# Gated block joining an mLSTM branch and a short convolution

A Trainium2 kernel in Tile, and a series of changes to it. Each change is traced through the code, then its result is given.

The weights are cut into the 1024-column units of `UNITS`, which sync DMAs load into `raw` tiles; for each unit ScalarE copies the tile into `wh`, or `keepH` for the last eight, and VectorE writes the remainder to `wl` or `keepL`. Pieces of `w_ada` are interleaved with the units in `stream`, and `ada_piece` reduces them on VectorE to the output gate and to the shift and scale that produce the normalised input `hH`, one k-block at a time. TensorE accumulates every projection in PSUM, and the mLSTM, whose decay weights are exponentials of gate sums minus a running maximum, runs as `fillers` between the matmuls. The loop over `UNITS` fixes the order of the instructions: `advance(n + HD)` prepares the weights two units ahead, and rotating buffers with the dependencies recorded between instructions hold back each reuse. The output stage keeps the last four k-steps of `w_out` on chip so that the second half of the tokens can finish after the first.

## The reference

~~~python
import jax, jax.numpy as jnp
from jax import lax
import numpy as np
D_MODEL = 2048
BATCH = 1
SEQ = 256
DEPTH = 1
MLSTM_HEADS = 8
MLSTM_QK_DIM = 128
MLSTM_V_DIM = 256
MLSTM_QK_WIDTH = MLSTM_HEADS * MLSTM_QK_DIM
MLSTM_V_WIDTH = MLSTM_HEADS * MLSTM_V_DIM
CHUNK = 64
CONV_WIDTH = D_MODEL
CONV_GROUPS = 16
CONV_K = 3
EPS = 1e-6
SPLIT_WIDTHS = (
    MLSTM_QK_WIDTH, MLSTM_QK_WIDTH,
    MLSTM_V_WIDTH, MLSTM_V_WIDTH, MLSTM_V_WIDTH,
    MLSTM_HEADS, MLSTM_HEADS,
    CONV_WIDTH, CONV_WIDTH, CONV_WIDTH, CONV_WIDTH,
    D_MODEL, D_MODEL,
)
IN_WIDTH = sum(SPLIT_WIDTHS)
kernel_name = "hybrid_mlstm_shortconv_gated_block"
def _split_offsets():
    offs, acc = [], 0
    for w in SPLIT_WIDTHS:
        offs.append(acc)
        acc += w
    return offs
def rms_norm(x, w):
    xf = x.astype(jnp.float32)
    y = xf * lax.rsqrt(jnp.mean(xf * xf, axis=-1, keepdims=True) + EPS)
    return (y * w.astype(jnp.float32)).astype(x.dtype)
def mlstm_chunkwise(q, k, v, i_pre, f_pre):
    f32 = jnp.float32
    bsz, s, h, dk = q.shape
    dv = v.shape[-1]
    nc = s // CHUNK
    def to_chunks(t):
        t = t.astype(f32).reshape((bsz, nc, CHUNK, h) + t.shape[3:])
        return jnp.moveaxis(t, (1, 3), (0, 2))
    qc = to_chunks(q) * (dk ** -0.5)
    kc = to_chunks(k)
    vc = to_chunks(v)
    log_i = to_chunks(i_pre)
    log_f = to_chunks(jax.nn.log_sigmoid(f_pre.astype(f32)))
    causal = jnp.tril(jnp.ones((CHUNK, CHUNK), dtype=bool))
    def step(carry, inp):
        c_state, n_state, m_state = carry
        qb, kb, vb, li, lf = inp
        b = jnp.cumsum(lf, axis=-1)
        g = b[..., -1]
        d_intra = b[..., :, None] - b[..., None, :] + li[..., None, :]
        d_intra = jnp.where(causal, d_intra, -jnp.inf)
        d_inter = b + m_state[..., None]
        m_row = jnp.maximum(d_inter, jnp.max(d_intra, axis=-1))
        w_intra = jnp.exp(d_intra - m_row[..., None])
        w_inter = jnp.exp(d_inter - m_row)
        scores = jnp.einsum('bhld,bhsd->bhls', qb, kb) * w_intra
        num = jnp.einsum('bhls,bhsv->bhlv', scores, vb) \
            + w_inter[..., None] * jnp.einsum('bhld,bhdv->bhlv', qb, c_state)
        den = jnp.sum(scores, axis=-1) + w_inter * jnp.einsum('bhld,bhd->bhl', qb, n_state)
        h_out = num / jnp.maximum(jnp.abs(den), jnp.exp(-m_row))[..., None]
        d_state = g[..., None] - b + li
        m_new = jnp.maximum(g + m_state, jnp.max(d_state, axis=-1))
        ws = jnp.exp(d_state - m_new[..., None])
        keep = jnp.exp(g + m_state - m_new)
        c_new = keep[..., None, None] * c_state + jnp.einsum('bhs,bhsd,bhsv->bhdv', ws, kb, vb)
        n_new = keep[..., None] * n_state + jnp.einsum('bhs,bhsd->bhd', ws, kb)
        return (c_new, n_new, m_new), h_out
    init = (jnp.zeros((bsz, h, dk, dv), f32), jnp.zeros((bsz, h, dk), f32), jnp.zeros((bsz, h), f32))
    _, hs = lax.scan(step, init, (qc, kc, vc, log_i, log_f))
    hs = jnp.moveaxis(hs, (0, 2), (1, 3))
    return hs.reshape(bsz, s, h, dv)
def causal_depthwise_conv(u, w):
    ch = u.shape[-1]
    return lax.conv_general_dilated(
        u, w[:, None, :].astype(u.dtype), window_strides=(1,), padding=[(CONV_K - 1, 0)],
        dimension_numbers=('NWC', 'WIO', 'NWC'), feature_group_count=ch)
def setup_inputs(seed: int = 0) -> dict:
    key = jax.random.key(seed)
    ks = jax.random.split(key, 16)
    d = D_MODEL
    nrm = jax.random.normal
    x = nrm(ks[0], (BATCH, SEQ, d), jnp.float32)
    c = nrm(ks[1], (BATCH, d), jnp.float32)
    norm1_w = 1.0 + 0.05 * nrm(ks[2], (DEPTH, d), jnp.float32)
    w_ada = 0.3 * d ** -0.5 * nrm(ks[3], (DEPTH, d, 3 * d), jnp.float32)
    b_ada = 0.02 * nrm(ks[4], (DEPTH, 3 * d), jnp.float32)
    w_in = d ** -0.5 * nrm(ks[5], (DEPTH, d, IN_WIDTH), jnp.float32)
    b_in = 0.02 * nrm(ks[6], (DEPTH, IN_WIDTH), jnp.float32)
    offs = _split_offsets()
    f_off = offs[6]
    b_in = b_in.at[:, f_off:f_off + MLSTM_HEADS].add(jnp.linspace(3.0, 6.0, MLSTM_HEADS, dtype=jnp.float32))
    conv_w = CONV_K ** -0.5 * nrm(ks[7], (DEPTH, CONV_K, CONV_WIDTH), jnp.float32)
    headnorm_w = 1.0 + 0.05 * nrm(ks[8], (DEPTH, MLSTM_V_WIDTH), jnp.float32)
    w_proj_a = MLSTM_V_WIDTH ** -0.5 * nrm(ks[9], (DEPTH, MLSTM_V_WIDTH, d), jnp.float32)
    w_proj_b = CONV_WIDTH ** -0.5 * nrm(ks[10], (DEPTH, CONV_WIDTH, d), jnp.float32)
    w_out = d ** -0.5 * nrm(ks[11], (DEPTH, d, d), jnp.float32)
    normf_w = 1.0 + 0.05 * nrm(ks[12], (d,), jnp.float32)
    return {"x": x, "c": c, "norm1_w": norm1_w, "w_ada": w_ada, "b_ada": b_ada,
            "w_in": w_in, "b_in": b_in, "conv_w": conv_w, "headnorm_w": headnorm_w,
            "w_proj_a": w_proj_a, "w_proj_b": w_proj_b, "w_out": w_out, "normf_w": normf_w}
def reference(x, c, norm1_w, w_ada, b_ada, w_in, b_in, conv_w, headnorm_w,
              w_proj_a, w_proj_b, w_out, normf_w):
    bsz, s, d = x.shape
    offs = _split_offsets()
    split_points = offs[1:]
    c_act = jax.nn.silu(c)
    for l in range(DEPTH):
        mod = c_act @ w_ada[l] + b_ada[l]
        shift, scale, gate = jnp.split(mod, 3, axis=-1)
        h = rms_norm(x, norm1_w[l]) * (1.0 + scale[:, None, :]) + shift[:, None, :]
        proj = h @ w_in[l] + b_in[l]
        (q, k, v, o, z_a, i_pre, f_pre, u, b_gate, c_gate, z_b, g_a, g_b) = \
            jnp.split(proj, split_points, axis=-1)
        h_a = mlstm_chunkwise(
            q.reshape(bsz, s, MLSTM_HEADS, MLSTM_QK_DIM),
            k.reshape(bsz, s, MLSTM_HEADS, MLSTM_QK_DIM),
            v.reshape(bsz, s, MLSTM_HEADS, MLSTM_V_DIM),
            i_pre, f_pre)
        h_a = jax.nn.sigmoid(o.astype(jnp.float32)).reshape(bsz, s, MLSTM_HEADS, MLSTM_V_DIM) * h_a
        h_a = rms_norm(h_a, headnorm_w[l].reshape(MLSTM_HEADS, MLSTM_V_DIM))
        h_a = h_a.reshape(bsz, s, MLSTM_V_WIDTH).astype(x.dtype) * jax.nn.silu(z_a)
        y_a = h_a @ w_proj_a[l]
        h_b = b_gate * causal_depthwise_conv(c_gate * u, conv_w[l])
        y_b = (h_b * jax.nn.silu(z_b)) @ w_proj_b[l]
        merged = jax.nn.sigmoid(g_a) * y_a + jax.nn.sigmoid(g_b) * y_b
        x = x + gate[:, None, :] * (merged @ w_out[l])
    return rms_norm(x, normf_w)
_drawn_inputs = setup_inputs
def setup_inputs(seed=0):
    import zlib
    import numpy as np
    out = dict(_drawn_inputs(seed))
    spreads = {}
    factors = {'norm1_w': 5.51, 'b_ada': 4.959, 'headnorm_w': 200.0}
    for name, (base, spread) in spreads.items():
        noise = np.random.default_rng([zlib.crc32(name.encode()), seed]).standard_normal(out[name].shape)
        drawn = base * np.exp(spread * noise) if base else spread * noise
        out[name] = __import__('jax').numpy.asarray(drawn.astype(out[name].dtype))
    for name, factor in factors.items():
        out[name] = (out[name] * factor).astype(out[name].dtype)
    return out
~~~

## The kernel

This version passes the check below.

~~~python
from collections import deque
from contextlib import ExitStack
import concourse.bass as bass
import concourse.tile as tile
from concourse import mybir
from concourse._compat import with_exitstack
F32 = mybir.dt.float32
F32R = mybir.dt.float32
AF = mybir.ActivationFunctionType
ALU = mybir.AluOpType
PSUM = bass.MemoryType.PSUM
S, D, NH, DK, DV = 256, 2048, 8, 128, 256
EPS = 1e-6
OFF = {"qk": 0, "v": 2048, "o": 4096, "z": 6144, "if": 8192, "u": 8208, "B": 10256, "C": 12304,
       "zb": 14352, "gA": 16400, "gB": 18448}
COLS = ["n1", "b_shift", "b_scale", "b_gate", "qk", "gA", "gB", "u", "B", "C", "zb", "cw0", "cw1", "cw2"]
COL = {n: 16 * i for i, n in enumerate(COLS)}
NCOL = 16 * len(COLS) + 1
ROWS = ["c", "v", "o", "z", "hn", "nf"]
SEGMENTS = [("qk", 0, 2), ("v", 0, 4), ("o", 0, 6), ("z", 0, 9), ("gA", 0, 16),
            ("qk", 2, 16), ("v", 4, 16), ("o", 6, 16), ("z", 9, 16)]
FEATURE = ("qk", "gA")
KEEP = 4
def units():
    for grp, k0, k1 in SEGMENTS:
        for k in range(k0, k1):
            for half in range(2):
                yield ("outer", grp, k, half)
    for i in range(2):
        yield ("if", "if", i, 0)
    for j in range(4):
        for i in range(8):
            yield ("inner", "gB", j, i)
    for j in range(4):
        for grp in ("u", "C", "B", "zb"):
            for i in range(8):
                yield ("inner", grp, j, i)
    for j in range(4):
        for grp in ("yA", "yB"):
            for i in range(8):
                yield ("inner", grp, j, i)
    for k in range(16):
        for half in range(2):
            yield ("out", "out", k, half)
UNITS = list(units())
@with_exitstack
def body(ctx: ExitStack, tc: tile.TileContext, wu, wa, xT_d, x_d, cols_d, rows_d, out_d):
    nc = tc.nc
    act, dve, pool, pe, sync = nc.scalar, nc.vector, nc.gpsimd, nc.tensor, nc.sync
    slots = ctx.enter_context(tc.tile_pool(name="slots", bufs=1))
    wp = ctx.enter_context(tc.tile_pool(name="wp", bufs=1))
    ps = ctx.enter_context(tc.tile_pool(name="ps", bufs=2, space=PSUM))
    ctx.enter_context(tc.manual_schedule())
    RAW, AB, HL, HD = 6, 4, 3, 2
    def slot(tag, shape, name, dt=F32):
        return slots.tile(shape, dt, name=name, tag=tag)
    def psum(tag, name):
        return ps.tile([128, 2, 512], F32, name=name, tag=tag)
    def bcast_row(name, lo=0, n=D):
        return bass.AP(tensor=rows_d.tensor, offset=rows_d.offset + ROWS.index(name) * D + lo, ap=[[0, 128], [1, n]])
    cols = slot("cols", [128, NCOL], "cols")
    ident = slot("ident", [128, 128], "ident")
    ones = slot("ones", [128, 128], "ones")
    eps_c = slot("eps", [128, 1], "eps_c")
    dummy = slot("dummy", [128, 1], "dummy")
    def col(name, i, n=1):
        return cols[:, COL[name] + i:COL[name] + i + n]
    c_b = slot("cb", [128, D], "c_b")
    xT = slot("s2", [128, 16, S], "xT")
    sync.dma_start(c_b, bcast_row("c"))
    sync.dma_start(cols, cols_d)
    for i in range(4):
        sync.dma_start(xT[:, 4 * i:4 * i + 4, :], xT_d[:, 4 * i:4 * i + 4, :])
    dve.memset(ones, 1.0)
    dve.memset(eps_c, EPS)
    dve.memset(dummy, 1.0)
    pool.affine_select(ident, ones, pattern=[[-1, 128]], compare_op=ALU.is_equal, fill=0.0, base=0,
                       channel_multiplier=1)
    NU = len(UNITS)
    pieces = [(part, k, half) for k in range(16) for part in (1, 0) for half in range(2)]
    pieces += [(2, k, half) for k in range(16) for half in range(2)]
    stream = []
    nxt = 0
    due = 4.0
    for u in range(NU):
        while nxt < len(pieces) and nxt < due:
            stream.append(("a", nxt))
            nxt += 1
        stream.append(("w", u))
        due += 1.6 if u < 2 else 0.86
    raw, head, rest, ada = {}, {}, {}, {}
    state = {"issued": 0, "done": 0, "w": 0, "a": 0}
    def issue():
        while state["issued"] < len(stream):
            what, n = stream[state["issued"]]
            if what == "w":
                if n >= state["w"] + RAW:
                    return
                raw[n] = wp.tile([128, 1024], F32, name=f"raw{n}", tag="raw", bufs=RAW)
                sync.dma_start(raw[n], wu[n])
            else:
                if n >= state["a"] + AB:
                    return
                ada[n] = wp.tile([128, 1024], F32, name=f"ada{n}", tag="ada", bufs=AB)
                part, k, half = pieces[n]
                sync.dma_start(ada[n], wa[part, k, half])
            state["issued"] += 1
    issue()
    act.activation(c_b, c_b, AF.Silu)
    act.activation(dummy, dummy, AF.Sqrt)
    ssq = psum("g", "ssq")
    for k in range(16):
        sq = wp.tile([128, S], F32, name=f"sq{k}", tag="t1k", bufs=3)
        act.activation(sq, xT[:, k, :], AF.Square)
        pe.matmul(ssq[:, 0, :S], lhsT=ones, rhs=sq, start=(k == 0), stop=(k == 15))
    rstd_b = slot("rstd", [128, S], "rstd_b")
    act.activation(rstd_b, ssq[:, 0, :S], AF.Sqrt, bias=eps_c, scale=1.0 / D)
    dve.reciprocal(rstd_b, rstd_b)
    for k in range(16):
        pool.tensor_tensor(xT[:, k, :], xT[:, k, :], rstd_b, op=ALU.mult)
    bs1 = slot("bs1", [128, 16], "bs1")
    dve.tensor_scalar(bs1, cols[:, COL["b_scale"]:COL["b_scale"] + 16], 1.0, None, op0=ALU.add)
    hH = slot("s0", [128, 16, S], "hH", F32R)
    hL = slot("s1", [128, 16, S], "hL", F32R)
    acc = slot("acc", [128, 3, 16, 2], "acc")
    ab = slot("ab", [128, 2, 16], "ab")
    gate = slot("gate", [128, 16], "gate")
    def ada_piece(n):
        part, k, half = pieces[n]
        t = ada.pop(n)
        dve.scalar_tensor_tensor(t, t, 1.0, c_b[:, half * 1024:half * 1024 + 1024], op0=ALU.mult, op1=ALU.mult,
                                 accum_out=acc[:, part, k, half:half + 1])
        if part == 0 and half == 1:
            a, b = ab[:, 0, k:k + 1], ab[:, 1, k:k + 1]
            dve.scalar_tensor_tensor(a, acc[:, 1, k, 0:1], bs1[:, k:k + 1], acc[:, 1, k, 1:2], op0=ALU.add, op1=ALU.add)
            dve.tensor_tensor(a, a, col("n1", k), op=ALU.mult)
            dve.scalar_tensor_tensor(b, acc[:, 0, k, 0:1], col("b_shift", k), acc[:, 0, k, 1:2], op0=ALU.add, op1=ALU.add)
            act.activation(hH[:, k, :], xT[:, k, :], AF.Identity, bias=b, scale=a)
            hk = wp.tile([128, S], F32, name=f"h{k}", tag="t1k", bufs=3)
            act.activation(hk, xT[:, k, :], AF.Identity, bias=b, scale=a)
            dve.tensor_tensor(hL[:, k, :], hk, hH[:, k, :].bitcast(F32), op=ALU.subtract)
        if n == len(pieces) - 1:
            dve.tensor_tensor(gate, acc[:, 2, :, 0], acc[:, 2, :, 1], op=ALU.add)
            dve.tensor_tensor(gate, gate, cols[:, COL["b_gate"]:COL["b_gate"] + 16], op=ALU.add)
    keepH, keepL = {}, {}
    def split(n):
        kind, grp, k, half = UNITS[n]
        if kind == "out" and k >= 16 - KEEP:
            i = (k - (16 - KEEP)) * 2 + half
            h, l = keepH[i], keepL[i]
        else:
            h = wp.tile([128, 1024], F32R, name=f"wh{n}", tag="wh", bufs=HL)
            l = wp.tile([128, 1024], F32R, name=f"wl{n}", tag="wl", bufs=HL)
        r = raw.pop(n)
        act.activation(h, r, AF.Copy)
        dve.tensor_tensor(l, r, h.bitcast(F32), op=ALU.subtract)
        head[n], rest[n] = h, l
    def advance(upto):
        while state["done"] < len(stream):
            what, n = stream[state["done"]]
            if what == "w":
                if n > upto:
                    return
                split(n)
                state["w"] = n + 1
            else:
                ada_piece(n)
                state["a"] = n + 1
            state["done"] += 1
            issue()
    def mm_feature(tiles, w, j, sH, sL, k, first, last):
        wH, wL = w
        nb = 4 * len(tiles)
        for b in range(nb):
            o = tiles[b // 4].rearrange("p a (b n) -> p (a b) n", b=2)[:, b % 4, :]
            c = slice(j + 128 * b, j + 128 * b + 128)
            pe.matmul(o, lhsT=wH[:, c], rhs=sH[:, k, :], start=first and b % 2 == 0, stop=last and b % 2 == 1, skip_group_check=True)
    def mm_token(o, w, c0, aH, aL, k, t, first, last, banks=(0, 1)):
        wH, wL = w
        ts = slice(128 * t, 128 * t + 128)
        for a, ww, st, en in ((aH, wH, first, last),):
            for b in banks:
                pe.matmul(o[:, b, :], lhsT=a[:, k, ts], rhs=ww[:, c0 + 512 * b:c0 + 512 * b + 512], start=st, stop=en,
                          skip_group_check=True)
    fillers = deque()
    def run_fillers(n):
        for _ in range(min(n, len(fillers))):
            fillers.popleft()()
    dest = {}
    visits = {}
    def outer_begin(grp):
        if grp not in dest:
            tag = {"qk": "s3", "v": "s4", "o": "s5", "z": "s6", "gA": "s7"}[grp]
            if grp == "v":
                dest[grp] = slot(tag, [128, 2, NH, DV + 1], "v_ext")
                dve.memset(dest[grp][:, :, :, DV:DV + 1], 1.0)
            elif grp in FEATURE:
                dest[grp] = slot(tag, [128, 16, S], grp)
            else:
                dest[grp] = slot(tag, [128, 2, D], grp)
        visits[grp] = visits.get(grp, 0) + 1
    def outer_evac(grp, half, tiles):
        d = dest[grp]
        for i, p in enumerate(tiles):
            if grp in FEATURE:
                b0 = half * 8 + 4 * i
                pv = p.rearrange("p a (b n) -> p (a b) n", b=2)
                if visits[grp] == 1:
                    for b in range(4):
                        act.activation(d[:, b0 + b, :], pv[:, b, :], AF.Identity, bias=col(grp, b0 + b))
                else:
                    dve.tensor_tensor(d[:, b0:b0 + 4, :], pv, d[:, b0:b0 + 4, :], op=ALU.add)
            else:
                if grp == "v":
                    dd = d[:, i, 4 * half:4 * half + 4, :DV]
                    pv = p.rearrange("p a (b n) -> p (a b) n", b=2)
                else:
                    dd = d[:, i, half * 1024:half * 1024 + 1024]
                    pv = p.rearrange("p a n -> p (a n)")
                if visits[grp] == 1:
                    act.activation(dd, pv, AF.Copy)
                else:
                    dve.tensor_tensor(dd, pv, dd, op=ALU.add)
    def add_bias(grp):
        d = dest[grp]
        for half in range(2):
            bc = slot("bc", [128, 1024], f"bias_{grp}{half}")
            sync.dma_start(bc, bcast_row(grp, half * 1024, 1024))
            for i in range(2):
                if grp == "v":
                    dd = d[:, i, 4 * half:4 * half + 4, :DV]
                    bb = bc.rearrange("p (h n) -> p h n", h=4)
                else:
                    dd, bb = d[:, i, half * 1024:half * 1024 + 1024], bc
                pool.tensor_tensor(dd, dd, bb, op=ALU.add)
    def activate(d, func):
        def part(i):
            return lambda: act.activation(d[:, i], d[:, i], func)
        return [part(i) for i in range(d.shape[1])]
    def outer_after(grp, last_visit):
        if not last_visit:
            if grp not in FEATURE:
                add_bias(grp)
            return
        d = dest[grp]
        if grp == "o":
            dv = d.rearrange("p t (a n) -> p (t a) n", a=2)
            fillers.extend(activate(dv, AF.Sigmoid))
        elif grp == "gA":
            dv = d.rearrange("p (a b) n -> p a (b n)", b=4)
            fillers.extend(activate(dv, AF.Sigmoid))
        elif grp == "z":
            dv = d.rearrange("p t (a n) -> p (t a) n", a=2)
            fillers.extend(activate(dv, AF.Silu))
            def headnorm(half):
                def go():
                    bc = slot("bc", [128, 1024], f"hn{half}")
                    sync.dma_start(bc, bcast_row("hn", half * 1024, 1024))
                    for i in range(2):
                        dd = d[:, i, half * 1024:half * 1024 + 1024]
                        pool.tensor_tensor(dd, dd, bc, op=ALU.mult)
                return go
            fillers.extend([headnorm(0), headnorm(1)])
    ml = {}
    def gates_rows(pif):
        R = slot("cb", [NH, 8, S], "gate_rows")
        ml["R"] = R
        act.activation(R[:, 0, :], pif[0:NH, 0, :S], AF.Identity, bias=cols[0:NH, NCOL - 1:NCOL])
        act.activation(R[:, 1, :], pif[32:32 + NH, 0, :S], AF.Identity, bias=cols[32:32 + NH, NCOL - 1:NCOL])
    def gates_math():
        R = ml["R"]
        r = [R[:, i, :] for i in range(8)]
        def one():
            dve.tensor_scalar(r[2], r[1], -1.0, None, op0=ALU.mult)
            dve.tensor_tensor(r[3], r[1], r[2], op=ALU.max)
            act.activation(r[3], r[3], AF.Exp, scale=-1.0)
        def two():
            dve.tensor_scalar(r[4], r[3], 1.0, None, op0=ALU.add)
            act.activation(r[5], r[4], AF.Ln)
            dve.tensor_scalar(r[6], r[4], -1.0, None, op0=ALU.add)
            dve.tensor_tensor(r[6], r[3], r[6], op=ALU.subtract)
            dve.reciprocal(r[7], r[4])
        def three():
            dve.tensor_tensor(r[6], r[6], r[7], op=ALU.mult)
            dve.tensor_tensor(r[5], r[5], r[6], op=ALU.add)
            dve.scalar_tensor_tensor(r[1], r[1], 0.0, r[5], op0=ALU.min, op1=ALU.subtract)
            dve.memset(r[2], 0.0)
            dve.tensor_tensor_scan(r[3], r[1], r[2], 0.0, op0=ALU.add, op1=ALU.add)
        def four():
            dve.tensor_tensor(r[0], r[0], r[3], op=ALU.subtract)
            dve.tensor_tensor_scan(r[4], r[0], r[0], 0.0, op0=ALU.max, op1=ALU.max)
            dve.tensor_scalar(r[5], r[4], -1.0, None, op0=ALU.mult)
            dve.scalar_tensor_tensor(r[6], r[3], -1.0, r[4], op0=ALU.mult, op1=ALU.subtract)
        return [one, two, three, four]
    def gates_cols():
        R = ml["R"]
        pt = psum("a", "gates_t")
        for t in range(2):
            ts = slice(128 * t, 128 * t + 128)
            pe.transpose(pt[:, 0, t * 8:t * 8 + 8], R[:, 0, ts], ident[0:NH, 0:NH])
            pe.transpose(pt[:, 0, 16 + t * 8:24 + t * 8], R[:, 6, ts], ident[0:NH, 0:NH])
        gc = slot("gcols", [128, 2, 2, NH], "gcols")
        ml["a"], ml["enm"] = gc[:, 0], gc[:, 1]
        act.activation(gc[:, 0].rearrange("p t h -> p (t h)"), pt[:, 0, 0:16], AF.Copy)
        act.activation(gc[:, 1].rearrange("p t h -> p (t h)"), pt[:, 0, 16:32], AF.Exp)
        ml["ss"] = slot("ss", [128, 2, NH], "ss")
    def stage_a(h):
        qk = dest["qk"]
        p = psum("a", f"sc{h}")
        q, k = qk[:, h, :], qk[:, NH + h, :]
        pe.matmul(p[:, 0, 0:256], lhsT=k[:, 0:128], rhs=q, start=True, stop=False, skip_group_check=True)
        pe.matmul(p[:, 0, 256:384], lhsT=k[:, 128:256], rhs=q[:, 128:256], start=False, stop=True, skip_group_check=True)
        pe.matmul(p[:, 1, 0:256], lhsT=ident[0:NH, h:h + 1].to_broadcast([NH, 128]), rhs=ml["R"][:, 5, :],
                  start=True, stop=True)
        ml["p", h] = p
    def stage_b(h):
        p = ml.pop(("p", h))
        d = wp.tile([128, 3, 128], F32, name=f"d{h}", tag="dmat", bufs=3)
        df = d.rearrange("p a n -> p (a n)")
        for lo, hi, t in ((0, 256, 0), (256, 384, 1)):
            dve.tensor_scalar(df[:, lo:hi], p[:, 1, 128 * t:256], ml["a"][:, t, h:h + 1], 0.0, op0=ALU.add, op1=ALU.min)
        act.activation(df, df, AF.Exp)
        pool.affine_select(d[:, 0:3:2, :], d[:, 0:3:2, :], pattern=[[0, 2], [1, 128]], compare_op=ALU.is_ge,
                           fill=0.0, base=0, channel_multiplier=-1)
        dve.scalar_tensor_tensor(df, p[:, 0, 0:384], DK ** -0.5, df, op0=ALU.mult, op1=ALU.mult)
        ml["d", h] = d
    def stage_c(h):
        d = ml.pop(("d", h))
        v = dest["v"]
        p = psum("a", f"num{h}")
        n = DV + 1
        pe.matmul(p[:, 0, :n], lhsT=d[:, 0, :], rhs=v[:, 0, h, :], start=True, stop=True)
        pe.matmul(p[:, 1, :n], lhsT=d[:, 1, :], rhs=v[:, 0, h, :], start=True, stop=False)
        pe.matmul(p[:, 1, :n], lhsT=d[:, 2, :], rhs=v[:, 1, h, :], start=False, stop=True)
        ml["n", h] = p
    def stage_d(h):
        p = ml.pop(("n", h))
        o = dest["o"]
        dn = wp.tile([128, 2, 1], F32, name=f"dn{h}", tag="dn", bufs=2)
        den = p[:, :, DV:DV + 1]
        act.activation(dn, den, AF.Abs)
        dve.tensor_tensor(dn, dn, ml["enm"][:, :, h:h + 1], op=ALU.max)
        dve.reciprocal(dn, dn)
        for t in range(2):
            ov = o[:, t, h * DV:h * DV + DV]
            dve.scalar_tensor_tensor(ov, p[:, t, :DV], dn[:, t, :], ov, op0=ALU.mult, op1=ALU.mult)
            junk = wp.tile([128, S], F32, name=f"junk{h}{t}", tag="t1k", bufs=3)
            act.activation(junk, ov, AF.Square, accum_out=ml["ss"][:, t, h:h + 1])
    def stage_e():
        ss = ml["ss"]
        act.activation(ss, ss, AF.Sqrt, bias=eps_c, scale=1.0 / DV)
        dve.reciprocal(ss, ss)
    def stage_y(h):
        o, z, ss = dest["o"], dest["z"], ml["ss"]
        for t in range(2):
            c = slice(h * DV, h * DV + DV)
            dve.scalar_tensor_tensor(o[:, t, c], o[:, t, c], ss[:, t, h:h + 1], z[:, t, c], op0=ALU.mult, op1=ALU.mult)
    def stage_t(i):
        o = dest["o"]
        if i == 0:
            ml["haH"] = slot("s3", [128, 16, S], "haH", F32R)
            ml["haL"] = slot("s4", [128, 16, S], "haL", F32R)
        p = psum("a", f"yt{i}")
        pv = p.rearrange("p a (b n) -> p (a b) n", b=2)
        for b in range(4):
            for t in range(2):
                kb = 4 * i + b
                pe.transpose(pv[:, b, 128 * t:128 * t + 128], o[:, t, 128 * kb:128 * kb + 128], ident)
        hh, ll = ml["haH"][:, 4 * i:4 * i + 4, :], ml["haL"][:, 4 * i:4 * i + 4, :]
        act.activation(hh, pv, AF.Copy)
        dve.tensor_tensor(ll, pv, hh.bitcast(F32), op=ALU.subtract)
        if i == 3:
            ml["x"] = slot("s5", [128, 2, D], "x_res")
            sync.dma_start(ml["x"], x_d.rearrange("(t p) d -> p t d", p=128))
    def queue_mlstm():
        n = NH
        fillers.extend(gates_math())
        fillers.append(gates_cols)
        for i in range(n + 3):
            def step(i=i):
                if 0 <= i - 3 < n:
                    stage_d(i - 3)
                if 0 <= i - 2 < n:
                    stage_c(i - 2)
                if 0 <= i - 1 < n:
                    stage_b(i - 1)
                if i < n:
                    stage_a(i)
            fillers.append(step)
        fillers.append(stage_e)
        for h in range(NH):
            fillers.append(lambda h=h: stage_y(h))
        for i in range(4):
            fillers.append(lambda i=i: stage_t(i))
    hb = {}
    def operands(grp):
        if grp == "yA":
            return ml["haH"], ml["haL"]
        if grp == "yB":
            return hb["H"], hb["L"]
        return hH, hL
    def inner_evac(grp, j, p):
        pv = p.rearrange("p a (b n) -> p (a b) n", b=2)
        blocks = [4 * j + b for b in range(4)]
        js = slice(4 * j, 4 * j + 4)
        if grp == "gB":
            g = wp.tile([128, 4, S], F32, name=f"gB{j}", tag="ada", bufs=AB)
            hb["g", j] = g
            for b in range(4):
                act.activation(g[:, b, :], pv[:, b, :], AF.Identity, bias=col("gB", blocks[b]))
        elif grp == "u":
            if j == 0:
                hb["cv"] = slot("cb", [128, 2, 4, S], "conv_tmp")
            u = hb["cv"][:, 0]
            for b in range(4):
                act.activation(u[:, b, :], pv[:, b, :], AF.Identity, bias=col("u", blocks[b]))
        elif grp == "C":
            cu = slot("bc", [128, 4, S + 2], f"cu{j}")
            u, y = hb["cv"][:, 0], hb["cv"][:, 1]
            pool.memset(cu[:, :, 0:2], 0.0)
            for b in range(4):
                dve.scalar_tensor_tensor(cu[:, b, 2:], pv[:, b, :], col("C", blocks[b]), u[:, b, :],
                                         op0=ALU.add, op1=ALU.mult)
            def conv(b):
                def go():
                    dve.tensor_scalar(y[:, b, :], cu[:, b, 0:S], col("cw0", blocks[b]), None, op0=ALU.mult)
                    dve.scalar_tensor_tensor(y[:, b, :], cu[:, b, 1:S + 1], col("cw1", blocks[b]), y[:, b, :],
                                             op0=ALU.mult, op1=ALU.add)
                    dve.scalar_tensor_tensor(y[:, b, :], cu[:, b, 2:S + 2], col("cw2", blocks[b]), y[:, b, :],
                                             op0=ALU.mult, op1=ALU.add)
                return go
            fillers.extend([conv(b) for b in range(4)])
        elif grp == "B":
            y = hb["cv"][:, 1]
            for b in range(4):
                dve.scalar_tensor_tensor(y[:, b, :], pv[:, b, :], col("B", blocks[b]), y[:, b, :],
                                         op0=ALU.add, op1=ALU.mult)
        elif grp == "zb":
            sz, y = hb["cv"][:, 0], hb["cv"][:, 1]
            for b in range(4):
                act.activation(sz[:, b, :], pv[:, b, :], AF.Silu, bias=col("zb", blocks[b]))
            if j == 0:
                hb["H"] = slot("s2", [128, 16, S], "hbH", F32R)
                hb["L"] = slot("s6", [128, 16, S], "hbL", F32R)
            def one():
                dve.tensor_tensor(y, y, sz, op=ALU.mult)
            def two():
                act.activation(hb["H"][:, js, :], y, AF.Copy)
                dve.tensor_tensor(hb["L"][:, js, :], y, hb["H"][:, js, :].bitcast(F32), op=ALU.subtract)
            fillers.extend([one, two])
        elif grp == "yA":
            g = dest["gA"][:, js, :]
            dve.tensor_tensor(g, pv, g, op=ALU.mult)
        elif grp == "yB":
            g = hb["g", j]
            dve.tensor_tensor(g, pv, g, op=ALU.mult)
            if j == 0:
                hb["mH"] = slot("s0", [128, 16, S], "mH", F32R)
                hb["mL"] = slot("s1", [128, 16, S], "mL", F32R)
            a = dest["gA"][:, js, :]
            dve.tensor_tensor(g, g, a, op=ALU.add)
            act.activation(hb["mH"][:, js, :], g, AF.Copy)
            dve.tensor_tensor(hb["mL"][:, js, :], g, hb["mH"][:, js, :].bitcast(F32), op=ALU.subtract)
    fin = {}
    def out_prepare():
        for i, tag in enumerate(("s2", "s6")):
            t = slot(tag, [128, 4, 1024], f"keepH{i}", F32R)
            for b in range(4):
                keepH[4 * i + b] = t[:, b, :]
        for i, tag in enumerate(("s3", "s4")):
            t = slot(tag, [128, 4, 1024], f"keepL{i}", F32R)
            for b in range(4):
                keepL[4 * i + b] = t[:, b, :]
    def gate_broadcast(i):
        def go():
            if i == 0:
                fin["gate_b"] = slot("cb", [128, D], "gate_b")
            p = psum("a", f"gate{i}")
            pf = p.rearrange("p a n -> p (a n)")
            for b in range(8):
                dg = wp.tile([128, 128], F32, name=f"dg{i}{b}", tag="dg", bufs=4)
                dve.tensor_scalar(dg, ident, gate[:, 8 * i + b:8 * i + b + 1], None, op0=ALU.mult)
                pe.matmul(pf[:, 128 * b:128 * b + 128], lhsT=ones, rhs=dg, start=(b % 4 == 0), stop=(b % 4 == 3),
                          skip_group_check=True)
            act.activation(fin["gate_b"][:, 1024 * i:1024 * i + 1024], pf, AF.Copy)
        return go
    def norm_weights():
        for i in range(2):
            fin["nf", i] = wp.tile([128, 1024], F32, name=f"nf{i}", tag="ada", bufs=AB)
            sync.dma_start(fin["nf", i], bcast_row("nf", 1024 * i, 1024))
    def out_evac(t, c, p):
        if "r" not in fin:
            fin["r"] = slot("s7", [128, 2, D], "r")
            fin["ss"] = slot("fss", [128, 2, 4], "fss")
            fin["tot"] = slot("tot", [128, 2, 1], "tot")
        cs = slice(512 * c, 512 * c + 512)
        r, x = fin["r"][:, t, cs], ml["x"][:, t, cs]
        dve.tensor_tensor(r, p, fin["gate_b"][:, cs], op=ALU.mult)
        dve.tensor_tensor(r, r, x, op=ALU.add)
        act.activation(x, r, AF.Square, accum_out=fin["ss"][:, t, c:c + 1])
        pool.tensor_tensor(r, r, fin["nf", c // 2][:, 512 * (c % 2):512 * (c % 2) + 512], op=ALU.mult)
        if c == 3:
            tot = fin["tot"][:, t, :]
            dve.tensor_reduce(tot, fin["ss"][:, t, :], axis=mybir.AxisListType.X, op=ALU.add)
            act.activation(tot, tot, AF.Sqrt, bias=eps_c, scale=1.0 / D)
            dve.reciprocal(tot, tot)
            for cc in range(4):
                ccs = slice(512 * cc, 512 * cc + 512)
                if cc % 2 == 0:
                    dve.tensor_scalar(fin["r"][:, t, ccs], fin["r"][:, t, ccs], tot, None, op0=ALU.mult)
                else:
                    act.activation(fin["r"][:, t, ccs], fin["r"][:, t, ccs], AF.Copy, scale=tot)
                sync.dma_start(out_d[128 * t:128 * t + 128, ccs], fin["r"][:, t, ccs])
    cur = {}
    n_visits = {}
    for g, _, _ in SEGMENTS:
        n_visits[g] = n_visits.get(g, 0) + 1
    for n, (kind, grp, k, half) in enumerate(UNITS):
        if kind == "out" and k == 0 and half == 0:
            run_fillers(len(fillers))
            norm_weights()
        if kind == "out" and n + HD >= NU - 2 * KEEP and not keepH:
            out_prepare()
        advance(n + HD)
        if kind == "outer":
            seg = next(s for s in SEGMENTS if s[0] == grp and s[1] <= k < s[2])
            first, last = k == seg[1], k == seg[2] - 1
            if first:
                if half == 0:
                    outer_begin(grp)
                tag = "ga"[half]
                cur[half] = [psum(tag, f"{grp}{k}{half}{i}") for i in range(2)]
            w = (head.pop(n), rest.pop(n))
            if grp in FEATURE:
                mm_feature(cur[half], w, 0, hH, hL, k, first, last)
            else:
                for t in range(2):
                    mm_token(cur[half][t], w, 0, hH, hL, k, t, first, last)
            if last:
                outer_evac(grp, half, cur[half])
                if half == 1:
                    outer_after(grp, visits[grp] == n_visits[grp])
            run_fillers(1)
        elif kind == "if":
            w = (head.pop(n), rest.pop(n))
            if k == 0:
                cur["if"] = psum("g", "if")
            o = cur["if"][:, 0, :S]
            for b in range(8):
                kk = 8 * k + b
                c = slice(128 * b, 128 * b + 128)
                pe.matmul(o, lhsT=w[0][:, c], rhs=hH[:, kk, :], start=(kk == 0), stop=(kk==15))
            if k == 1:
                gates_rows(cur["if"])
                queue_mlstm()
        elif kind == "inner":
            if half == 0:
                cur["g"] = psum("g", f"{grp}{k}")
            w = (head.pop(n), rest.pop(n))
            sH, sL = operands(grp)
            mm_feature([cur["g"]], w, 0, sH, sL, 2 * half, half == 0, False)
            mm_feature([cur["g"]], w, 512, sH, sL, 2 * half + 1, False, half == 7)
            if half == 7:
                inner_evac(grp, k, cur["g"])
                if grp == "gB" and k == 3:
                    for j in range(4):
                        gv = hb["g", j].rearrange("p a n -> p (a n)")
                        fillers.append(lambda gv=gv: act.activation(gv, gv, AF.Sigmoid))
                if grp == "yA" and k == 2:
                    fillers.extend([gate_broadcast(0), gate_broadcast(1)])
            run_fillers(1)
        else:
            if k == 0:
                for t in range(2):
                    cur[t, half] = psum("ga"[t], f"out{t}{half}")
            w = (head[n], rest[n])
            kept = k >= 16 - KEEP
            mm_token(cur[0, half], w, 0, hb["mH"], hb["mL"], k, 0, k == 0, k == 15)
            if kept:
                if k == 15:
                    for b in range(2):
                        out_evac(0, 2 * half + b, cur[0, half][:, b, :])
            else:
                mm_token(cur[1, half], w, 0, hb["mH"], hb["mL"], k, 1, k == 0, False)
                head.pop(n)
                rest.pop(n)
    for c in range(4):
        half, b = divmod(c, 2)
        for k in range(16 - KEEP, 16):
            n = NU - 2 * (16 - k) + half
            mm_token(cur[1, half], (head[n], rest[n]), 0, hb["mH"], hb["mL"], k, 1, False, k == 15, banks=(b,))
        out_evac(1, c, cur[1, half][:, b, :])
def kernel(**inputs):
    import numpy as np
    import concourse.bacc as _bacc
    import concourse.tile as _tile
    from concourse.bass_utils import run_bass_kernel_spmd as _run
    a = {k: np.asarray(v) for k, v in inputs.items()}
    w_in, wpa, wpb, w_out = a["w_in"][0], a["w_proj_a"][0], a["w_proj_b"][0], a["w_out"][0]
    b_in = a["b_in"][0]
    w_if = np.zeros((D, 128), w_in.dtype)
    w_if[:, 0:NH] = w_in[:, OFF["if"]:OFF["if"] + NH]
    w_if[:, 32:32 + NH] = w_in[:, OFF["if"] + NH:OFF["if"] + 2 * NH]
    def unit(kind, grp, k, half):
        if kind == "outer":
            c = OFF[grp] + 1024 * half
            return w_in[128 * k:128 * k + 128, c:c + 1024]
        if kind == "out":
            return w_out[128 * k:128 * k + 128, 1024 * half:1024 * half + 1024]
        if kind == "if":
            return w_if[1024 * k:1024 * k + 1024].reshape(8, 128, 128).transpose(1, 0, 2).reshape(128, 1024)
        src, c = {"yA": (wpa, 0), "yB": (wpb, 0)}.get(grp, (w_in, OFF.get(grp)))
        blk = src[256 * half:256 * half + 256, c + 512 * k:c + 512 * k + 512]
        return blk.reshape(2, 128, 512).transpose(1, 0, 2).reshape(128, 1024)
    wu = np.stack([unit(*u) for u in UNITS])
    wa = np.ascontiguousarray(a["w_ada"][0].T).reshape(3, 16, 128, 2, 1024).transpose(0, 1, 3, 2, 4)
    x = a["x"][0]
    xT = np.ascontiguousarray(x.T).reshape(16, 128, S).transpose(1, 0, 2)
    def c16(v):
        return v.reshape(-1, 128).T
    b_ada = a["b_ada"][0]
    parts = {"n1": a["norm1_w"][0], "b_shift": b_ada[0:D], "b_scale": b_ada[D:2 * D], "b_gate": b_ada[2 * D:],
             "cw0": a["conv_w"][0, 0], "cw1": a["conv_w"][0, 1], "cw2": a["conv_w"][0, 2]}
    bif = np.zeros((128, 1), b_in.dtype)
    bif[0:NH, 0] = b_in[OFF["if"]:OFF["if"] + NH]
    bif[32:32 + NH, 0] = b_in[OFF["if"] + NH:OFF["if"] + 2 * NH]
    cols = np.concatenate([c16(parts[n] if n in parts else b_in[OFF[n]:OFF[n] + D]) for n in COLS] + [bif], axis=1)
    rows = np.stack([a["c"][0], b_in[OFF["v"]:OFF["v"] + D], b_in[OFF["o"]:OFF["o"] + D],
                     b_in[OFF["z"]:OFF["z"] + D], a["headnorm_w"][0], a["normf_w"]])
    arrays = {"wu": wu, "wa": wa, "xT": xT, "x": x, "cols": cols, "rows": rows}
    arrays = {k: np.ascontiguousarray(v) for k, v in arrays.items()}
    nc = _bacc.Bacc("TRN2", target_bir_lowering=False, num_devices=1, dynamic_dma_scratch_size=1024)
    aps = [nc.dram_tensor(k, v.shape, mybir.dt.from_np(v.dtype), kind="ExternalInput").ap() for k, v in arrays.items()]
    aps.append(nc.dram_tensor("out", (S, D), F32, kind="ExternalOutput").ap())
    with _tile.TileContext(nc) as tc:
        body(tc, *aps)
    r = _run(nc, [arrays], core_ids=[0])
    return r.results[0]["out"].reshape(1, S, D)
~~~

## The check

Each version is built for the chip and then run in the instruction-level simulator with its race detector on. The run must end, and the outputs must be finite and agree with the reference within bounds. A version can fail by a data race (a PSUM bank conflict among them), a semaphore race, a deadlock, NaN or inf, wrong values, a read of memory that it has not written, or a refusal by the build. The simulator fills memory that was never written with NaN and refuses most reads of bytes that still belong to an earlier tile. Tile gives a tile its slot at its first write; tiles of one tag take their slots in the order in which the code first writes them, while other ready work may be reordered; a deadlock over slots is found when the kernel is built.

## Change 1, to the kernel above

~~~diff
--- before.py
+++ after.py
@@ -5,7 +5,7 @@
 from concourse import mybir
 from concourse._compat import with_exitstack
 F32 = mybir.dt.float32
-F32R = mybir.dt.float32
+F32R = mybir.dt.float32r
 AF = mybir.ActivationFunctionType
 ALU = mybir.AluOpType
 PSUM = bass.MemoryType.PSUM
@@ -17,10 +17,12 @@
 COL = {n: 16 * i for i, n in enumerate(COLS)}
 NCOL = 16 * len(COLS) + 1
 ROWS = ["c", "v", "o", "z", "hn", "nf"]
-SEGMENTS = [("qk", 0, 2), ("v", 0, 4), ("o", 0, 6), ("z", 0, 9), ("gA", 0, 16),
-            ("qk", 2, 16), ("v", 4, 16), ("o", 6, 16), ("z", 9, 16)]
+SEGMENTS = [("qk", 0, 7), ("v", 0, 3), ("o", 0, 4), ("z", 0, 6), ("gA", 0, 11),
+            ("qk", 7, 16), ("v", 3, 16), ("o", 4, 16), ("z", 6, 16), ("gA", 11, 16)]
+ADA = (2.5, 0.74, 0.4)
 FEATURE = ("qk", "gA")
 KEEP = 4
+WARM = (14, 0, 4, 12)
 def units():
     for grp, k0, k1 in SEGMENTS:
         for k in range(k0, k1):
~~~

The change makes `F32R` the type `float32r`, redraws `SEGMENTS` so that `qk` begins with seven k-steps and `gA` takes two visits, and adds the constants `ADA` and `WARM`. Two things are to be checked: whether every `hH[:, k, :]` is written by `ada_piece` before the new unit order multiplies with it, and whether the single `wH`–`hH` product in `float32r` keeps the outputs within bounds.

Piece `4*k + 3` of `pieces` has part 0 and half 1, and in it `ada_piece` writes `hH[:, k, :]`. The loop that fills `stream` starts at `due = 4.0` and has `due += 1.6 if u < 2 else 0.86`, so `due` is 7.2 + 0.86·(u − 2) from unit 2 on. At unit n, `advance(n + HD)` runs everything ahead of unit n + 3.

Under `("qk", 0, 7)` unit n multiplies with k = n // 2. For k = 2, at unit 4, `due` at u = 7 is 11.5: pieces 0 to 11 have run, and piece 11 is the writer. For k = 3, at unit 6, `due` at u = 9 is 13.22: only pieces 0 to 13 have run. Piece 15 stands just ahead of unit 12, so unit 9 runs it. `mm_feature` issues its matmul with `rhs=sH[:, k, :]` for k = 3 before any write to that block, so there is no writer to wait for.

At the second place both operands are `float32r`, but the run ends at this read, before an output exists to compare.

Verdict: it reads memory that it has not written, or goes out of bounds.

Result: the version read memory that it had not written, or went out of bounds.

~~~text
RuntimeError: Attempt to read data for sbuf tensor hH_165 (id: 36) accessed memory that's uninitialized
~~~

## Change 2, to the kernel above

~~~diff
--- before.py
+++ after.py
@@ -178,7 +178,7 @@
     def mm_token(o, w, c0, aH, aL, k, t, first, last, banks=(0, 1)):
         wH, wL = w
         ts = slice(128 * t, 128 * t + 128)
-        for a, ww, st, en in ((aH, wH, first, last),):
+        for a, ww, st, en in ((aH, wH, first, False), (aH, wL, False, False), (aL, wH, False, last)):
             for b in banks:
                 pe.matmul(o[:, b, :], lhsT=a[:, k, ts], rhs=ww[:, c0 + 512 * b:c0 + 512 * b + 512], start=st, stop=en,
                           skip_group_check=True)
~~~

The change makes `mm_token` accumulate three products, `aH` with `wH`, `aH` with `wL` and `aL` with `wH`, where it had one. Two things are to be checked: whether `start` falls only on the first matmul into each bank of a group, and whether the `wl`, `keepL` and `aL` tiles hold written, still-live residuals at every call that now reads them.

Each `psum` tile is `[128, 2, 512]` in float32, so `o[:, b, :]` is one 2 KiB bank. Only the triple `(aH, wH, first, False)` carries `first`, and it visits each bank once, ahead of the other two products. The Trainium skill's page "PSUM — Partial Sum Buffer" states that such a matmul clears its bank's written bits and that later ones add where a bit is set. Each token half has its own tile, and the closing loop passes `first` as False, so no running sum is cleared.

`split` writes `l` for every unit, and `advance(n + HD)` has run it before unit n. Three `wl` buffers serve units n to n + 2; unit n + 2 has to wait for no later buffer than that of unit n − 1, whose matmuls come earlier. The eight kept units write `keepL`, and their `rest[n]` is not popped. `hL[:, k, :]` comes from the same piece as `hH[:, k, :]`; the tightest token step, `v` at k = 3 in unit 10, needs 16 pieces and has 17. `mL` is complete before the `out` units. With `F32R` equal to float32 the residuals are zero, so the sums keep their values.

Verdict: it passes the check.

Result: the version passed the check.

## Change 3, to the kernel above

~~~diff
--- before.py
+++ after.py
@@ -138,11 +138,16 @@
             act.activation(hH[:, k, :], xT[:, k, :], AF.Identity, bias=b, scale=a)
             hk = wp.tile([128, S], F32, name=f"h{k}", tag="t1k", bufs=3)
             act.activation(hk, xT[:, k, :], AF.Identity, bias=b, scale=a)
+            if k == 0:
+                split_head(0)
             dve.tensor_tensor(hL[:, k, :], hk, hH[:, k, :].bitcast(F32), op=ALU.subtract)
         if n == len(pieces) - 1:
             dve.tensor_tensor(gate, acc[:, 2, :, 0], acc[:, 2, :, 1], op=ALU.add)
             dve.tensor_tensor(gate, gate, cols[:, COL["b_gate"]:COL["b_gate"] + 16], op=ALU.add)
     keepH, keepL = {}, {}
+    def split_head(n):
+        head[n] = wp.tile([128, 1024], F32R, name=f"wh{n}", tag="wh", bufs=HL)
+        dve.tensor_copy(head[n], raw[n])
     def split(n):
         kind, grp, k, half = UNITS[n]
         if kind == "out" and k >= 16 - KEEP:
~~~

The change adds `split_head`, which `ada_piece` calls at `k == 0` to allocate a `wh` tile and copy `raw[0]` into it on the vector engine. Two things are to be checked: whether `raw[0]` has been issued and not yet popped when that call is made, and whether the extra `wh` tile gives up its slot so that `split(0)` and later units can rotate through `HL` buffers.

`due = 4.0` puts pieces 0 to 3, all of k = 0, ahead of unit 0 in `stream`. The first `issue()` loads those four, as `AB` is 4, then sets `raw[0]` and starts its DMA, and returns at piece 4. Piece 3 is the one with part 0 and half 1, so `ada_piece(3)` calls `split_head(0)`; `raw.pop(n)` stands in `split(0)`, the next item of `stream`. `raw[0]` is therefore present, and its DMA waits for no buffer.

The extra tile has one accessor, `dve.tensor_copy(head[n], raw[n])`, because `split(0)` binds `head[0]` to a second `wh` tile, which the matmuls read. The first writes under tag `wh` come in the order extra, unit 0, unit 1, unit 2. With `HL` of 3, unit 2 takes the extra tile's buffer once the copy has ended, and the copy depends on no other tile than `raw[0]`, whose load is already issued. Unit 3 is split in `advance(3)` at unit 1 and takes unit 0's buffer, after the matmuls of unit 0. From there each unit n + 3 follows the matmuls of unit n, so no wait closes a circle.

Verdict: it passes the check.

Result: the version passed the check.

## Change 4, on top of change 2

This one passes the check and is taken as given; later changes start from it.

~~~diff
--- before.py
+++ after.py
@@ -5,7 +5,7 @@
 from concourse import mybir
 from concourse._compat import with_exitstack
 F32 = mybir.dt.float32
-F32R = mybir.dt.float32
+F32R = mybir.dt.float32r
 AF = mybir.ActivationFunctionType
 ALU = mybir.AluOpType
 PSUM = bass.MemoryType.PSUM
@@ -549,7 +549,9 @@
             for b in range(8):
                 kk = 8 * k + b
                 c = slice(128 * b, 128 * b + 128)
-                pe.matmul(o, lhsT=w[0][:, c], rhs=hH[:, kk, :], start=(kk == 0), stop=(kk==15))
+                pe.matmul(o, lhsT=w[0][:, c], rhs=hH[:, kk, :], start=(kk == 0), stop=False)
+                pe.matmul(o, lhsT=w[0][:, c], rhs=hL[:, kk, :], start=False, stop=False)
+                pe.matmul(o, lhsT=w[1][:, c], rhs=hH[:, kk, :], start=False, stop=(kk == 15))
             if k == 1:
                 gates_rows(cur["if"])
                 queue_mlstm()
~~~

## Change 5, on top of change 4

~~~diff
--- before.py
+++ after.py
@@ -174,7 +174,9 @@
         for b in range(nb):
             o = tiles[b // 4].rearrange("p a (b n) -> p (a b) n", b=2)[:, b % 4, :]
             c = slice(j + 128 * b, j + 128 * b + 128)
-            pe.matmul(o, lhsT=wH[:, c], rhs=sH[:, k, :], start=first and b % 2 == 0, stop=last and b % 2 == 1, skip_group_check=True)
+            pe.matmul(o, lhsT=wH[:, c], rhs=sH[:, k, :], start=first and b % 2 == 0, stop=False, skip_group_check=True)
+            pe.matmul(o, lhsT=wH[:, c], rhs=sL[:, k, :], start=False, stop=False, skip_group_check=True)
+            pe.matmul(o, lhsT=wL[:, c], rhs=sH[:, k, :], start=False, stop=last and b % 2 == 1, skip_group_check=True)
     def mm_token(o, w, c0, aH, aL, k, t, first, last, banks=(0, 1)):
         wH, wL = w
         ts = slice(128 * t, 128 * t + 128)
@@ -316,12 +318,11 @@
     def stage_b(h):
         p = ml.pop(("p", h))
         d = wp.tile([128, 3, 128], F32, name=f"d{h}", tag="dmat", bufs=3)
-        df = d.rearrange("p a n -> p (a n)")
-        for lo, hi, t in ((0, 256, 0), (256, 384, 1)):
-            dve.tensor_scalar(df[:, lo:hi], p[:, 1, 128 * t:256], ml["a"][:, t, h:h + 1], 0.0, op0=ALU.add, op1=ALU.min)
-        act.activation(df, df, AF.Exp)
+        act.activation(d[:, 0:2, :].rearrange("p a n -> p (a n)"), p[:, 1, 0:256], AF.Exp, bias=ml["a"][:, 0, h:h + 1])
+        act.activation(d[:, 2, :], p[:, 1, 128:256], AF.Exp, bias=ml["a"][:, 1, h:h + 1])
         pool.affine_select(d[:, 0:3:2, :], d[:, 0:3:2, :], pattern=[[0, 2], [1, 128]], compare_op=ALU.is_ge,
                            fill=0.0, base=0, channel_multiplier=-1)
+        df = d.rearrange("p a n -> p (a n)")
         dve.scalar_tensor_tensor(df, p[:, 0, 0:384], DK ** -0.5, df, op0=ALU.mult, op1=ALU.mult)
         ml["d", h] = d
     def stage_c(h):
~~~

The change makes `mm_feature` accumulate three products per block, and makes `stage_b` compute `Exp` straight from PSUM with a bias, without the clamp at zero. Two things are to be checked: whether `affine_select` replaces every entry whose unclamped exponent can be positive, even an infinite one, and whether the `start` flags preserve the sums of both blocks that share a bank.

`p[:, 1, 0:256]` holds −M_l, the negated running maximum `R[:, 5, :]`, on every partition, and the bias `ml["a"][:, 0, h:h + 1]` is a_s. The first `Exp` thus takes a_s − M_l for s below 128 and every l, l < s included. a is the input gate minus the running sum of log-sigmoid f. With `norm1_w` scaled by 5.51 and `w_in` by `d ** -0.5`, f deviates by about 5.5 around head 0's bias of 3.0, so a rises by about 1.1 a step. At l = 0 and s = 127 the exponent is near 140, and float32 overflows above 88.7.

In `stage_b(0)` the activation therefore produces inf before `affine_select` runs, and the check fails a version for inf. The select puts `fill=0.0` over exactly those entries, but after the activation has produced the infinities, so the version fails by the rule against inf.

At the second place, an even block's `start` clears the shared bank's bits before the odd block is written. The odd block's first product overwrites and the rest add, so both sums hold.

Verdict: it produces NaN or inf.

Result: the version produced NaN or inf.

~~~text
NonfiniteError: dt.float32@sc0_4807_set+512:[[1024, 128], [1, 256]]_acted has 2821 nonfinite elements, 8.6090087890625%
~~~
